# Layer-boundary normalisation: the third chunk's rate is read from PSUM in place, and the first drains, square sums and weight splits are reordered across the engines

A Trainium2 kernel in raw Bass, reviewed for correctness before it was run.

## The reference

~~~python
import math
import jax, jax.numpy as jnp
from jax import lax
import numpy as np
D_MODEL = 1024
BATCH = 1
SEQ = 256
DEPTH = 2
DEC_BATCH = 1
DEC_SEQ = 1024
PAST_LEN = 128
HEAD_DIM = 64
D_MIX = D_MODEL
D_DIL = 3 * D_MIX // 8
D_NA = D_MIX // 4
D_CONV = D_MIX - D_DIL - D_NA
N_DIL_HEADS = D_DIL // HEAD_DIM
N_NA_HEADS = D_NA // HEAD_DIM
D_IN = 3 * D_MIX
CONV_WIDTH = 3
DIL_BRANCHES = ((128, 1), (512, 4), (2048, 16))
DIL_BLOCK = 128
GRID_W = 64
NA_ROWS = 8
NA_COLS = 16
NA_COL_BLOCK = 16
NA_KEY_COLS = 32
ROPE_THETA = 10000.0
D_FF = -(-8 * D_MODEL // (3 * 256)) * 256
RMS_EPS = 1e-6
kernel_name = 'hybrid_bidir_conv_dilated_natten_encoder'
def rmsnorm(x, g):
    xf = x.astype(jnp.float32)
    y = xf * lax.rsqrt(jnp.mean(xf * xf, axis=-1, keepdims=True) + RMS_EPS)
    return (y * g.astype(jnp.float32)).astype(x.dtype)
def rope(x, pos):
    hd = x.shape[-1]
    inv = 1.0 / (ROPE_THETA ** (jnp.arange(0, hd, 2, dtype=jnp.float32) / hd))
    ang = pos[:, None] * inv[None, :]
    cos = jnp.cos(ang)[None, :, None, :]
    sin = jnp.sin(ang)[None, :, None, :]
    x1, x2 = jnp.split(x.astype(jnp.float32), 2, axis=-1)
    out = jnp.concatenate([x1 * cos - x2 * sin, x1 * sin + x2 * cos], axis=-1)
    return out.astype(x.dtype)
def masked_softmax(scores, mask):
    s = jnp.where(mask, scores, -jnp.inf)
    lse = jax.nn.logsumexp(s, axis=-1, keepdims=True)
    return jnp.exp(s - lse), lse[..., 0]
def dilated_branch(q, k, v, window, dilation):
    b, h, s, hd = q.shape
    half = window // (2 * dilation)
    L = s // dilation
    qb = math.gcd(L, DIL_BLOCK)
    nb = L // qb
    klen = qb + 2 * half
    def residues(t):
        return t.reshape(b, h, L, dilation, hd).swapaxes(2, 3)
    qr = residues(q).reshape(b, h, dilation, nb, qb, hd)
    pad = ((0, 0), (0, 0), (0, 0), (half, half), (0, 0))
    kp = jnp.pad(residues(k), pad)
    vp = jnp.pad(residues(v), pad)
    blk = np.arange(nb)
    kk = np.arange(klen)
    qq = np.arange(qb)
    idx = blk[:, None] * qb + kk[None, :]
    kw = kp[:, :, :, idx, :]
    vw = vp[:, :, :, idx, :]
    scores = jnp.einsum('bhrnqe,bhrnke->bhrnqk', qr, kw,
                        preferred_element_type=jnp.float32) * (hd ** -0.5)
    off = kk[None, :] - half - qq[:, None]
    key_pos = idx - half
    mask = (np.abs(off) <= half)[None] & ((key_pos >= 0) & (key_pos < L))[:, None, :]
    p, lse = masked_softmax(scores, mask)
    out = jnp.einsum('bhrnqk,bhrnke->bhrnqe', p.astype(v.dtype), vw,
                     preferred_element_type=jnp.float32)
    out = out.reshape(b, h, dilation, L, hd).swapaxes(2, 3).reshape(b, h, s, hd)
    lse = lse.reshape(b, h, dilation, L).swapaxes(2, 3).reshape(b, h, s)
    return out, lse
def dilated_attention(q, k, v):
    outs, lses = [], []
    for window, dilation in DIL_BRANCHES:
        o, l = dilated_branch(q, k, v, window, dilation)
        outs.append(o)
        lses.append(l)
    w = jax.nn.softmax(jnp.stack(lses, axis=0), axis=0)
    return jnp.einsum('gbhs,gbhse->bhse', w, jnp.stack(outs, axis=0))
def neighbourhood_attention(q, k, v, rpb):
    b, h, s, hd = q.shape
    rows = s // GRID_W
    wr = min(NA_ROWS, rows)
    ncb = GRID_W // NA_COL_BLOCK
    nk = wr * NA_KEY_COLS
    r = np.arange(rows)
    row_start = np.clip(r - wr // 2, 0, rows - wr)
    key_rows = row_start[:, None] + np.arange(wr)
    c0 = np.arange(ncb) * NA_COL_BLOCK
    kc0 = np.clip(c0 - NA_COLS // 2, 0, GRID_W - NA_KEY_COLS)
    key_cols = kc0[:, None] + np.arange(NA_KEY_COLS)
    key_idx = (key_rows[:, None, :, None] * GRID_W
               + key_cols[None, :, None, :]).reshape(rows, ncb, nk)
    kg = k[:, :, key_idx, :]
    vg = v[:, :, key_idx, :]
    qg = q.reshape(b, h, rows, ncb, NA_COL_BLOCK, hd)
    scores = jnp.einsum('bhrcqe,bhrcke->bhrcqk', qg, kg,
                        preferred_element_type=jnp.float32) * (hd ** -0.5)
    qc = c0[:, None] + np.arange(NA_COL_BLOCK)
    col_start = np.clip(qc - NA_COLS // 2, 0, GRID_W - NA_COLS)
    kcol = np.broadcast_to(key_cols[:, None, :], (ncb, wr, NA_KEY_COLS)).reshape(ncb, nk)
    col_ok = (kcol[:, None, :] >= col_start[:, :, None]) & (kcol[:, None, :] < col_start[:, :, None] + NA_COLS)
    drow = np.broadcast_to(key_rows[:, :, None] - r[:, None, None], (rows, wr, NA_KEY_COLS)).reshape(rows, nk)
    dcol = kcol[:, None, :] - qc[:, :, None]
    ri = drow + NA_ROWS - 1
    ci = np.clip(dcol + NA_COLS - 1, 0, 2 * NA_COLS - 2)
    bias = rpb[:, ri[:, None, None, :], ci[None, :, :, :]]
    scores = scores + bias[None].astype(jnp.float32)
    p, _ = masked_softmax(scores, col_ok)
    out = jnp.einsum('bhrcqk,bhrcke->bhrcqe', p.astype(v.dtype), vg,
                     preferred_element_type=jnp.float32)
    return out.reshape(b, h, s, hd)
def short_conv_mixer(gate_b, gate_c, h_in, conv_w):
    u = gate_c * h_in
    conv = lax.conv_general_dilated(
        u, conv_w[:, None, :].astype(u.dtype), window_strides=(1,),
        padding=((CONV_WIDTH // 2, CONV_WIDTH // 2),),
        dimension_numbers=('NWC', 'WIO', 'NWC'), feature_group_count=u.shape[-1])
    return gate_b * conv
def encoder_layer(x, g_pre_mix, w_in, conv_w, rpb, w_out, g_post_mix,
                  g_pre_ffn, w_gate, w_up, w_down, g_post_ffn):
    b, s, _ = x.shape
    hn = rmsnorm(x, g_pre_mix)
    proj = hn @ w_in
    sizes = [D_DIL] * 3 + [D_NA] * 3 + [D_CONV] * 3
    cuts = list(np.cumsum(sizes)[:-1])
    q_d, k_d, v_d, q_n, k_n, v_n, gate_b, gate_c, h_in = jnp.split(proj, cuts, axis=-1)
    pos = jnp.arange(s, dtype=jnp.float32)
    heads = lambda t, n: t.reshape(b, s, n, HEAD_DIM)
    to_bhsd = lambda t: t.transpose(0, 2, 1, 3)
    qd = to_bhsd(rope(heads(q_d, N_DIL_HEADS), pos))
    kd = to_bhsd(rope(heads(k_d, N_DIL_HEADS), pos))
    vd = to_bhsd(heads(v_d, N_DIL_HEADS))
    y_dil = dilated_attention(qd, kd, vd).astype(x.dtype)
    y_dil = y_dil.transpose(0, 2, 1, 3).reshape(b, s, D_DIL)
    qn = to_bhsd(heads(q_n, N_NA_HEADS))
    kn = to_bhsd(heads(k_n, N_NA_HEADS))
    vn = to_bhsd(heads(v_n, N_NA_HEADS))
    y_na = neighbourhood_attention(qn, kn, vn, rpb).astype(x.dtype)
    y_na = y_na.transpose(0, 2, 1, 3).reshape(b, s, D_NA)
    y_conv = short_conv_mixer(gate_b, gate_c, h_in, conv_w)
    mixed = jnp.concatenate([y_dil, y_na, y_conv], axis=-1) @ w_out
    x = x + rmsnorm(mixed, g_post_mix)
    hf = rmsnorm(x, g_pre_ffn)
    f = (jax.nn.silu(hf @ w_gate) * (hf @ w_up)) @ w_down
    return x + rmsnorm(f, g_post_ffn)
def setup_inputs(seed: int = 0) -> dict:
    key = jax.random.key(seed)
    ks = jax.random.split(key, 14)
    nrm = lambda k, shape, scale: jax.random.normal(k, shape, jnp.float32) * scale
    gain = lambda k: 1.0 + 0.05 * jax.random.normal(k, (DEPTH, D_MODEL), jnp.float32)
    return {
        'x_prompt': nrm(ks[0], (BATCH, SEQ, D_MODEL), 1.0),
        'x_sample': nrm(ks[1], (DEC_BATCH, DEC_SEQ, D_MODEL), 1.0),
        'g_pre_mix': gain(ks[2]),
        'w_in': nrm(ks[3], (DEPTH, D_MODEL, D_IN), D_MODEL ** -0.5),
        'conv_w': nrm(ks[4], (DEPTH, CONV_WIDTH, D_CONV), CONV_WIDTH ** -0.5),
        'rpb': nrm(ks[5], (DEPTH, N_NA_HEADS, 2 * NA_ROWS - 1, 2 * NA_COLS - 1), 0.2),
        'w_out': nrm(ks[6], (DEPTH, D_MIX, D_MODEL), D_MIX ** -0.5),
        'g_post_mix': gain(ks[7]),
        'g_pre_ffn': gain(ks[8]),
        'w_gate': nrm(ks[9], (DEPTH, D_MODEL, D_FF), D_MODEL ** -0.5),
        'w_up': nrm(ks[10], (DEPTH, D_MODEL, D_FF), D_MODEL ** -0.5),
        'w_down': nrm(ks[11], (DEPTH, D_FF, D_MODEL), D_FF ** -0.5),
        'g_post_ffn': gain(ks[12]),
    }
def reference(x_prompt, x_sample, g_pre_mix, w_in, conv_w, rpb, w_out, g_post_mix,
              g_pre_ffn, w_gate, w_up, w_down, g_post_ffn):
    y_prompt = x_prompt
    y_sample = x_sample
    for l in range(DEPTH):
        y_prompt = encoder_layer(y_prompt, g_pre_mix[l], w_in[l], conv_w[l], rpb[l], w_out[l],
                                 g_post_mix[l], g_pre_ffn[l], w_gate[l], w_up[l], w_down[l],
                                 g_post_ffn[l])
        y_sample = encoder_layer(y_sample, g_pre_mix[l], w_in[l], conv_w[l], rpb[l], w_out[l],
                                 g_post_mix[l], g_pre_ffn[l], w_gate[l], w_up[l], w_down[l],
                                 g_post_ffn[l])
    return (y_prompt, y_sample)
_drawn_inputs = setup_inputs
def setup_inputs(seed=0):
    import zlib
    import numpy as np
    out = dict(_drawn_inputs(seed))
    spreads = {}
    factors = {}
    for name, (base, spread) in spreads.items():
        noise = np.random.default_rng([zlib.crc32(name.encode()), seed]).standard_normal(out[name].shape)
        drawn = base * np.exp(spread * noise) if base else spread * noise
        out[name] = __import__('jax').numpy.asarray(drawn.astype(out[name].dtype))
    for name, factor in factors.items():
        out[name] = (out[name] * factor).astype(out[name].dtype)
    return out
~~~

## The kernel before

This version passed the check below.

Parts that the change does not touch are left out, as marked.

~~~python
from contextlib import ExitStack
import numpy as np
import concourse.bass as bass
from concourse import mybir
F32 = mybir.dt.float32
F32R = mybir.dt.float32r
ALU = mybir.AluOpType
ACT = mybir.ActivationFunctionType
P = 128
DEPTH = 2
D = 1024
KT = D // P
S_SAMPLE, S_PROMPT = 1024, 256
T = S_SAMPLE + S_PROMPT
CHUNKS = ((0, 512), (512, 512), (1024, 256))
NCH = len(CHUNKS)
OCHUNKS = ((0, 384), (384, 384), (768, 256), (1024, 256))
NOC = len(OCHUNKS)
TILES = T // P
HD = 64
D_DIL, D_NA, D_CONV = 384, 256, 384
D_IN = 3 * D
D_FF = 2816
FT = D_FF // P
GRID_W, NA_ROWS, NA_COLS = 64, 8, 16
EPS = 1e-6
SCRATCH = 256
MASKED = -1e30
SCALE = HD ** -0.5
TOP = 229247
DIL_UNITS = [(i, h, 3 * (i // 4), 6) for i in range(8) for h in range(2)] + \
            [(i, h, 8, 2) for i in (8, 9) for h in range(2)]
STEP = 4
HALF_S = S_SAMPLE // 2
# ... lines 35 to 42 left out
NA_UNITS = [(i, h) + na_keys(i) for i in range(TILES) for h in range(2)]
NU = len(DIL_UNITS)
NP = NU // 2
BLOCKS = 5
DIL = (0, 1, 2)
LAST = 4
MIXED_ORDER = (0, 1, 2, 3, 5, 6, 7, LAST)
MIXED_PIECES = ((0, 2), (2, 4), (5, 7), (7, 8), (LAST, LAST + 1))
V_TILES = ((0, 0, (0, 1, 2, 3)), (1, 0, (4, 5, 6, 7)), (3, 0, (8, 9)))
V_STEPPED = ((2, 0, ((0, 1), (1, 1), (2, 1), (3, 1))), (6, 0, ((0, 0), (1, 0))), (6, 2 * P, ((2, 0), (3, 0))))
FILL_BANK = 7
Y_BANK = 6
COVER_BANKS = (5, 4, FILL_BANK)
SUM_BANK = 7
WARM = 16
CONV_AT = (1, 513, S_SAMPLE + 2)
AHEAD = 9
VISITS = [(u, (0,)) for u in range(AHEAD)] + [(u, (0, 1)) for u in range(AHEAD, FT)] + \
         [(u, (1,)) for u in range(AHEAD)]
NV = len(VISITS)
TURNS = [(v, u, g) for v, (u, gs) in enumerate(VISITS) for g in gs]
NT = len(TURNS)
PRODUCTS = ("A11", "S2", "A12", "S3", "S1", "A22", "S4")
NPR = len(PRODUCTS)
BLOCK = {"A21": 0, "S3": 0, "A11": 1, "A12": 2, "A22": 3, "S4": 4, "S1": 5, "S2": 6}
OPERAND = {"A11": "B11", "A12": "B21", "A22": "T4", "S4": "B22", "S1": "T1", "S3": "T3", "S2": "T2"}
SUMS = ("S1", "S2", "S3", "S4")
FORD = list(range(AHEAD, FT)) + list(range(AHEAD))
END = 9
PARTS = [(s, s, FORD[2 * s:2 * s + 2]) for s in range(END)] + [(END, END, FORD[18:20]), (END, END + 1, FORD[20:22])]
HOME = (1, 0, 2, 1, 0, 2, 1, 0, 2, 1, 0)
OUT_ORDER = (tuple(range(KT)),) * 3 + (tuple(reversed(range(KT))),)
NEEDS = (0, 1, 1, 2)
# ... lines 76 to 81 left out
NEAR = HALF_S + P
LOG_STEPPED = (P + 3 + NEAR, P + 3 + NEAR + P)
LOG_PROMPT = LOG_STEPPED[1] + P
NLOG = LOG_PROMPT + 3 * P
# ... lines 86 to 103 left out
COVER = (("c", 0), ("b", 0), ("h", 1), ("b", 1), ("c", 2))
FILL = ((("h", 0), ("k", 1), ("q", 1), ("v", 1)),
# ... lines 106 to 109 left out
FILL_FROM = (0, 0, 1, 1, 1)
FILL_WIDTH = ((2, 2, 1) * 4, (2, 2, 1) * 4, (2,) * 9, (2,) * 9, (3,) * 6)
# ... lines 112 to 126 left out
SLOT, WEIGHTS = {}, []
# ... lines 128 to 138 left out
NSLOT = 14
SPLIT_BESIDE = ({0: ("k", 1), 4: ("q", 1), 6: ("v", 1), 8: ("b", 0), 11: ("k", 2), 16: ("q", 2)},
# ... lines 141 to 144 left out
SPLIT = Numbered(WEIGHTS)
# ... lines 146 to 152 left out
def first_block(L):
    return [(L, part, 0, c) for c in range(NCH) for part in "kqv"]
def down(L, s, c):
    return [(L, "d", s, c, nb) for nb in range(KT)]
def groups():
    order = first_block(0)
    for L in range(DEPTH):
# ... lines 160 to 162 left out
        for s in range(END + 1):
            for c in range(NCH):
                order += down(L, s, c)
        if L + 1 < DEPTH:
            order += first_block(L + 1)
    return order
GROUP = Numbered(groups())
DN = [g for g in GROUP if g[1] == "d"]
DN_AT = {g: n for n, g in enumerate(DN)}
OUT = [g for g in GROUP if g[1] == "o"]
OUT_AT = {g: n for n, g in enumerate(OUT)}
YO_DONE = Numbered(OUT)
ACC_DONE = Numbered(DN)
HH_DONE = Numbered([(L, f) for L in range(DEPTH) for f in FORD])
HL_DONE = Numbered([(L, f) for L in range(DEPTH) for f in FORD])
TURN = Numbered([(L, t) for L in range(DEPTH) for t in range(NT)])
VISIT = Numbered([(L, v) for L in range(DEPTH) for v in range(NV)])
# ... lines 180 to 186 left out
DRAIN = Numbered(drains())
ROPED = [g for g in DRAIN if g[1] in "kq" and g[2] in DIL]
SINE, COSINE, ROPE = Numbered(ROPED), Numbered(ROPED), Numbered(ROPED)
# ... lines 190 to 192 left out
SWAP = [Numbered([key for key in ROPED if beside(key) == own]) for own in (False, True)]
CONVS = [(L, j, c) for L in range(DEPTH) for j in range(3) for c in range(NCH)]
SCALED_C, SCALED_Y = Numbered(CONVS), Numbered(CONVS)
SPLITS = [(L, p, b, c) for L in range(DEPTH) for b in range(BLOCKS) for c in range(NCH) for p in "kq"]
STACK_HI, STACK_LO = Numbered(SPLITS), Numbered(SPLITS)
EVENTS = [(-1, "x", c) for c in range(NCH)]
for L in range(DEPTH):
    EVENTS += [(2 * L, k[0], int(k[1])) for k in ("y0", "x0", "y1", "x1", "y2", "y3", "x2", "x3")]
    EVENTS += [(2 * L + 1, "y", c) for c in range(NCH)]
    if L + 1 < DEPTH:
        EVENTS += [(2 * L + 1, "x", c) for c in range(NCH)]
SUMMED, MEANT, INVERTED, SPREAD = (Numbered(EVENTS) for _ in range(4))
IN_PLACE = [(2 * L + 1, "y", c) for L in range(DEPTH - 1) for c in (0, 1)]
RSTD = Numbered([event for event in EVENTS if event not in IN_PLACE])
def sum_bank(event):
    return Y_BANK if event in IN_PLACE and event[2] == 1 else SUM_BANK
def sum_bank_before(event):
    same = [ev for ev in EVENTS if sum_bank(ev) == sum_bank(event)]
    at = same.index(event)
# ... lines 212 to 232 left out
SQUARE_PACE = {1: (0, 0, 3, 3, 2, 0, 0, 0), 2: (0, 0, 0, 2, 2, 2, 2, 0)}
FOLDED = (2, 3)
# ... lines 235 to 237 left out
def squares():
    order = sum((eight(-1, "x", c) for c in range(NCH)), [])
    for L in range(DEPTH):
        e = 2 * L
# ... lines 242 to 250 left out
SQUARE = Numbered(squares())
ON_VECTOR = [(-1, "x", 0), (-1, "x", 1)] + [(2 * L + 1, "x", 1) for L in range(DEPTH - 1)]
DIRECT = [(e, "x", 2) for e in range(-1, 2 * DEPTH - 1, 2)] + [(2 * L + 1, "y", 1) for L in range(DEPTH)] + \
         [(2 * L, kind, c) for L in range(DEPTH) for kind, c in (("x", 1), ("y", 3), ("x", 3))]
ALONE = (2 * DEPTH - 1, "y", 2)
ADD = Numbered([q for q in SQUARE if folded(q[:3]) and q[3] == 7 or not folded(q[:3]) and q[3] and q[:3] not in ON_VECTOR and q[:3] != ALONE and not (q[:3] in DIRECT and q[3] >= KT - 2)])
ADD_V = Numbered([q for q in SQUARE if q[3] and q[:3] in ON_VECTOR])
Z_STEPS = [(e, "x", c, k) for e in range(2 * DEPTH) for c in range(len(chunks_of(e))) for k in range(KT)]
Z_HALF = Numbered(Z_STEPS)
Z = Numbered(Z_STEPS)
XHI = Numbered([q for q in SQUARE if q[1] == "x" and q[0] % 2])
LOW_ON_VECTOR = [(2 * L + 1, "x", 1, k) for L in range(DEPTH - 1) for k in (5, 6, 7)]
XLO = Numbered([q for q in SQUARE if q[1] == "x" and q[0] % 2 and q[0] < 0] +
               [q for L in range(DEPTH - 1) for q in LOW_ON_VECTOR if q[0] == 2 * L + 1] +
               [q for q in SQUARE if q[1] == "x" and q[0] % 2 and q[0] > 0 and q[2] == 2])
XSCALED = Numbered([q for q in SQUARE if q[1] == "x" and q[0] % 2 and q[0] > 0 and q[2] < 2])
XLO_P = Numbered([q for q in SQUARE if q[1] == "x" and q[0] % 2 and q[0] > 0 and q[2] < 2 and q not in LOW_ON_VECTOR])
TP_BASE = [0]
for nb in range(DEPTH * BLOCKS):
    TP_BASE.append(TP_BASE[-1] + quad_starts(units_of(nb % BLOCKS))[-1])
V_BASE = [0]
for nb in range(DEPTH * BLOCKS):
    V_BASE.append(V_BASE[-1] + len(v_groups(nb % BLOCKS)))
MIX_ORDER = ("T1", "T2", "T4", "T3")
XNORM = Numbered([(L, c, k) for L in range(DEPTH) for c in range(NOC) for k in range(KT)])
MIXSUM = Numbered([(L, g, t) for L in range(DEPTH) for g in range(2) for t in MIX_ORDER])
SUM_ORDER = ("S1", "S3", "S2", "S4")
HIGH_ORDER = (("raw", "S3", "S4", "S1", "S2"),) + (("S1", "raw", "S3", "S2", "S4"),) * (NV - 1)
RAW_ORDER = ("A22", "A11", "A12")
LOW_V = ("S2", "S3", "S1")
EVENTS_OVER = 9
AFTER = {"B11": "T1", "B21": "T4", "B22": "T3", "T1": "T2", "T2": "T4", "T3": "T3", "T4": "T4"}
HIGH_OF = (("B11", "T2", "B21", "T3", "T1", "T4", "B22"), ("B11", "B21", "B22", "T1", "T2", "T4", "T3"))
CHI = Numbered([(L, g, k) for L in range(DEPTH) for g in range(2) for k in HIGH_OF[g]])
POOL_LOW = ((), ("B11", "B21", "T1", "T4", "B22"))
VECTOR_LOW = (("B11", "T2", "B21", "T3", "T1", "T4", "B22"), ("T2", "T3"))
CLO_P = Numbered([(L, g, k) for L in range(DEPTH) for g in range(2) for k in POOL_LOW[g]])
CLO_V = Numbered([(L, g, k) for L in range(DEPTH) for g in range(2) for k in VECTOR_LOW[g]])
ACC_AFTER = (((1, 2), (1, 3)), ((1, 4),), ((1, 5), (1, 6)), ((1, 7),), ((2, 0), (2, 1)),
             ((2, 2), (2, 3), (2, 4)), ((2, 5), (2, 6)), ((2, 7),))
MIXED = Numbered([(L, c, n) for L in range(DEPTH) for c in range(NOC) for n in range(len(MIXED_PIECES))])
def constants():
# ... lines 293 to 313 left out
    cmask = np.tile(np.where(ok, 0.0, MASKED).astype(f), (2, 1))
    eye_ones = np.concatenate([np.eye(P, dtype=f), np.ones((P, P), f)], 1)
    return np.ascontiguousarray(np.concatenate([cos128, sin128, log, cmask], 1)), eye_ones
def build(nc, xt, w_in, w_out, w_gu, w_down, gains, conv_w, rpb, tables, small, mixed,
          parked, hidden, out):
    with ExitStack() as ctx:
# ... lines 320 to 326 left out
        XH = [place(f"XH{c}", [P, KT, n], F32R) for c, (t0, n) in enumerate(CHUNKS)]
        x_at = at[0]
        XL = [place(f"XL{c}", [P, KT, n], F32R) for c, (t0, n) in enumerate(CHUNKS)]
        X = [place(f"X{c}", [P, KT, n], offset=x_at + KT * t0 * 4) for c, (t0, n) in enumerate(CHUNKS)]
        XS = [place(f"XS{c}", [P, KT, n], offset=x_at + KT * t0 * 4) for c, (t0, n) in enumerate(CHUNKS[:2])]
        SQA = place("SQA", [P, KT, CHUNKS[2][1]], offset=SCRATCH)
        RS = place("RS", [P, T])
        w_at = at[0]
        at[0] += 5 * 8192
        EYE = place("EYE", [P, 2 * P])
        ident, ones = EYE[:, 0:P], EYE[:, P:2 * P]
        G = place("G", [P, DEPTH * 4 * KT])
        EPSC = place("EPSC", [P, 1])
        TINY = place("TINY", [P, 8])
        RQ, HALF = TINY[:, 0:4], TINY[:, 4:8]
        RI = place("RI", [P, 4])
# ... lines 343 to 345 left out
        WH = [place(f"WH{s}", [P, KT, P], F32R, offset=o) for s, o in enumerate(slots)]
        WL = [place(f"WL{s}", [P, KT, P], F32R, offset=o + 4096) for s, o in enumerate(slots)]
        RAW = [place(f"RAW{s}", [P, KT, P], offset=o + 4096) for s, o in enumerate(slots)]
        QH = place("QH", [P, T], F32R, offset=base)
        QL = place("QL", [P, T], F32R, offset=base + 5120)
        KH = place("KH", [P, T], F32R, offset=base + 10240)
        KL = place("KL", [P, T], F32R, offset=base + 15360)
        V = place("V", [P, TILES, 2, P], F32R, offset=base + 20480)
        YB = place("YB", [P, T], offset=base + 30720)
        TC = place("TC", [P, T + 4], offset=base + 35840)
        PR = place("PR", [P, 2, 6 * P], offset=base + 40992)
        pt = (w_at + 4 * 8192, base + 51232)
        PT = [place(f"PT{i}", [P, 2, 6, P], F32R, offset=o) for i, o in enumerate(pt)]
        VS = [place(f"VS{i}", [P, n, 2, P], F32R, offset=o)
              for i, (n, o) in enumerate(((4, base + 47136), (2, w_at + 4 * 8192 + 6144), (2, base + 95872)))]
        RAW_OF = {part: place("R" + part, [P, T], offset=base + 57376 + 5120 * n)
                  for n, part in enumerate("kqv")}
        TA = place("TA", [P, T + 4], offset=base + 72736)
        SW = [place(f"SW{i}", [P, 512], offset=base + o) for i, o in enumerate((77888, 40992))]
        TAB = place("TAB", [P, 2 * T + NLOG], offset=base + 79936)
        COS, SIN, LOG = TAB[:, 0:T], TAB[:, T:2 * T], TAB[:, 2 * T:]
        CMASK = place("CMASK", [P, GRID_W], offset=base + 82080)
        EB = place("EB", [P, 2, 14, GRID_W], offset=base + 82976)
        IB = place("IB", [P, 2, 10, GRID_W], offset=base + 90176)
        STAT = place("STAT", [P, 16], offset=base + 97920)
        NM, SM, NM_NEAR, CW = STAT[:, 0:4], STAT[:, 4:8], STAT[:, 8:12], STAT[:, 12:15]
        YS = place("YS", [P, 2, P], offset=base + 97984)
        RC = place("RC", [P, 2, HD], offset=base + 99008)
        MH = [place(f"MH{c}", [P, KT, n], F32R, offset=SCRATCH + KT * t0 * 4) for c, (t0, n) in enumerate(OCHUNKS)]
        ML = [place(f"ML{c}", [P, KT, n], F32R, offset=x_at + KT * t0 * 4) for c, (t0, n) in enumerate(OCHUNKS)]
        MX = [place(f"MX{c}", [P, KT, n], offset=x_at + KT * t0 * 4) for c, (t0, n) in enumerate(OCHUNKS)]
        YO = [place(f"YO{c}", [P, KT, n], offset=base + KT * t0 * 4) for c, (t0, n) in enumerate(OCHUNKS)]
        ACC = [place(f"ACC{c}", [P, KT, n], offset=base + KT * t0 * 4) for c, (t0, n) in enumerate(CHUNKS)]
        SQ = {k: place(f"SQ{k}", [P, 2, 512], offset=base + o) for k, o in (("y", 40992), ("x", 45088))}
        SS = {k: place(f"SS{k}", [P, 512], offset=base + o) for k, o in (("y", 49184), ("x", 51232))}
        RT = [place(f"RT{i}", [P, 512], offset=base + 53280 + 2048 * i) for i in range(2)]
        OSQ = {k: place(f"OSQ{k}", [P, 2, 384], offset=base + o) for k, o in (("y", 40992), ("x", 47136))}
        OSS = [place(f"OSS{i}", [P, 384], offset=base + o) for i, o in enumerate((44064, 45600, 50208))]
        ORT = [place(f"ORT{i}", [P, 384], offset=base + 51744 + 1536 * i) for i in range(2)]
# ... lines 385 to 396 left out
        CF = [{k: place(f"CF{g}{k}", [P, 4, n], offset=o) for k, o in low_at[g].items()} for g, n in enumerate(widths)]
        CL = [{k: place(f"CL{g}{k}", [P, 4, n], F32R, offset=o) for k, o in low_at[g].items()} for g, n in enumerate(widths)]
        CH = [{k: place(f"CH{g}{k}", [P, 4, n], F32R, offset=o) for k, o in high_at[g].items()} for g, n in enumerate(widths)]
        wide = ((14592, SCRATCH), (28928, 43264))
        GH = [place(f"GH{i}", [P, 7, 4, P], F32R, offset=wide[i][0]) for i in range(2)]
        GL = [place(f"GL{i}", [P, 7, 4, P], F32R, offset=wide[i][1]) for i in range(2)]
        GR = [place(f"GR{i}", [P, 7, 4, P], offset=wide[i][1]) for i in range(2)]
        hh_at = (base + 77856, base + 57376, x_at)
        HH = [[place(f"HH{i}{t}", [P, T], F32R, offset=o + 5120 * t) for t in range(2)] for i, o in enumerate(hh_at)]
        HL = [[place(f"HL{i}{t}", [P, T], F32R, offset=o + 10240 + 5120 * t) for t in range(2)] for i, o in enumerate(hh_at)]
        HF = [[place(f"HF{i}{t}", [P, T], offset=o + 10240 + 5120 * t) for t in range(2)] for i, o in enumerate(hh_at)]
        PS = ctx.enter_context(nc.psum_tensor("PS", [P, 8, 512], F32))
        def sem(name):
            return ctx.enter_context(nc.semaphore(name))
# ... lines 411 to 585 left out
        def _(sp):
            views = {"k": w_in, "q": w_in, "v": w_in, "c": w_in, "h": w_in, "b": w_in, "o": w_out,
                     "d": w_down}
            def column(kind, i):
                if kind in "kqv":
                    part = "qkv".index(kind)
                    return part * 3 + i if i in DIL else 9 + part * 2 + i - 3
# ... lines 593 to 605 left out
            def swap(L, part, b, c):
                n = CHUNKS[c][1]
                key = (L, part, b, c)
                own = beside(key)
                sp.wait_ge(s_drained, DRAIN[key])
                at = SWAP[own].step(key) and SWAP[own][key]
                if at > 1:
                    sp.wait_ge(s_rope, ROPE[list(SWAP[own])[at - 2]])
                for q in range(4):
                    o = q ^ 1
                    sp.dma_start(SW[own][32 * o:32 * o + 32, 0:n], RAW_OF[part][32 * q:32 * q + 32, span(c)]) \
                        .then_inc(s_swap[own], 16)
            def residual(e, c):
                L = e // 2
                sp.wait_ge(s_group, GROUP[L, "d", END - 1, 2, KT - 1])
# ... lines 621 to 631 left out
            def residual_mixed(e, c):
                L = e // 2
                sp.wait_ge(s_group, GROUP[L, "o", OUT_ORDER[c][-1], c])
                for cc in range(NCH) if L else ():
                    sp.wait_ge(s_zst[cc], 16 * L)
                src = parked[1] if L else xt
# ... lines 638 to 807 left out
        def _(pool):
            def low(unit):
                s = SLOT[unit]
                pool.wait_ge(s_hi, SPLIT[unit])
                nc.gpsimd.tensor_tensor(WL[s][:, :, :], RAW[s][:, :, :], WH[s][:, :, :].bitcast(F32),
                                        ALU.subtract).then_inc(s_lo, 1)
            def add(e, kind, c, k):
                if k == 0 or (e, kind, c) in DIRECT and k >= KT - 2:
                    return
                n = chunks_of(e)[c][1]
                pool.wait_ge(s_sq, SQUARE[e, kind, c, k])
                if k > 1:
                    pool.wait_ge(s_add, ADD[e, kind, c, k - 1])
                into = sums(e, kind, c)[:, 0:n]
                nc.gpsimd.tensor_tensor(into, into, pair_of(e, kind, c)[:, k % 2, 0:n], ALU.add) \
                    .then_inc(s_add, ADD.step((e, kind, c, k)))
            def fold(e, c):
                kept = MX[c]
                pool.wait_ge(s_sq, SQUARE[e, "x", c, 7])
                nc.gpsimd.tensor_tensor(kept[:, 0:4, :], kept[:, 0:4, :], kept[:, 4:8, :], ALU.add) \
                    .then_inc(s_add, ADD.step((e, "x", c, 7)))
            def invert(e, kind, c):
                nj = chunks_of(e)[c][1] // P
                pool.wait_ge(s_meant, MEANT[e, kind, c])
                nc.gpsimd.tensor_tensor(RI[:, 0:nj], RQ[:, 0:nj], HALF[:, 0:nj], ALU.pow) \
                    .then_inc(s_inverted, INVERTED.step((e, kind, c)))
            def raw_low(L, v, name):
                m = BLOCK[name]
                pool.wait_ge(s_whi, high_weights(L, v, "raw"))
                pool.wait_ge(s_wsum, summed_weights(L, v, {"A22": "S1", "A11": "S2", "A12": "S4"}[name]))
                nc.gpsimd.tensor_tensor(GL[v % 2][:, m, :, :], GR[v % 2][:, m, :, :],
                                        GH[v % 2][:, m, :, :].bitcast(F32), ALU.subtract).then_inc(s_wlo_raw, 1)
            def weight_sum_low(L, v):
                m = BLOCK["S4"]
                pool.wait_ge(s_whi, high_weights(L, v, "S4"))
                pool.wait_ge(s_wsum, summed_weights(L, v, "S4"))
                nc.gpsimd.tensor_tensor(GL[v % 2][:, m, :, :], GR[v % 2][:, m, :, :],
                                        GH[v % 2][:, m, :, :].bitcast(F32), ALU.subtract).then_inc(s_wlo_s4, 1)
            def hidden2(L, t):
                n = widths[TURNS[t][2]]
                pool.wait_ge(s_up2, TURN[L, t])
                pool.wait_ge(s_silu2, TURN[L, t])
                nc.gpsimd.tensor_tensor(U2T[t % 2][:, 0:n], U2T[t % 2][:, 0:n], U3T[t % 2][:, 0:n], ALU.mult) \
                    .then_inc(s_hid2, 1)
            def combination_low(L, g, name):
                pool.wait_ge(s_chi, CHI[L, g, name])
                pool.wait_ge(s_mixsum, MIXSUM[L, g, AFTER[name]])
                nc.gpsimd.tensor_tensor(CL[g][name][:, :, :], CF[g][name][:, :, :], CH[g][name][:, :, :].bitcast(F32),
                                        ALU.subtract).then_inc(s_clo_p, CLO_P.step((L, g, name)))
            def stream_low(e, c, k):
                key = (e, "x", c, k)
                pool.wait_ge(s_xh, XHI[key])
                nc.gpsimd.tensor_tensor(XL[c][:, k, :], XS[c][:, k, :], XH[c][:, k, :].bitcast(F32), ALU.subtract) \
                    .then_inc(s_xl_p, XLO_P.step(key))
            def scale_gate(L, j):
                for c in range(NCH):
                    pool.wait_ge(s_drained, DRAIN[L, "c", j, c])
                    nc.gpsimd.tensor_tensor(TA[:, span(c)], TA[:, span(c)], RS[:, span(c)], ALU.mult) \
                        .then_inc(s_scaled_c, SCALED_C.step((L, j, c)))
            def scale_taps(L, j):
                pool.wait_ge(s_tap, 3 * (3 * L + j + 1))
                for c in range(NCH):
                    own = TA[:, CONV_AT[c] - 1:CONV_AT[c] - 1 + CHUNKS[c][1]]
                    nc.gpsimd.tensor_tensor(own, own, RS[:, span(c)], ALU.mult) \
                        .then_inc(s_scaled_y, SCALED_Y.step((L, j, c)))
            def spread_inverse(pair):
                pool.wait_ge(s_inverse, pair + 1)
                if pair:
                    pool.wait_ge(s_rb, pair)
                a = 2 * (pair % 2)
                nc.gpsimd.tensor_copy(RC[:, :, :], SM[:, a:a + 2].unsqueeze(2).to_broadcast([P, 2, HD])) \
                    .then_inc(s_recip, 1)
            def mixed_low(L, c, m):
                b0, b1 = MIXED_PIECES[m]
                pool.wait_ge(s_mhi, MIXED[L, c, m])
                src = YB[:, ospan(c)] if b0 == LAST else conv_mixed(c) if b1 == KT else MX[c][:, b0:b1, :]
                dst, high_part = ML[c][:, b0:b1, :], MH[c][:, b0:b1, :]
# ... lines 885 to 887 left out
            nc.gpsimd.memset(HALF[:, :], -0.5).then_inc(s_half, 1)
            pool.wait_ge(s_half, 1)
            for c in range(NCH):
                for k in range(KT) if c == 2 else ():
                    add(-1, "x", c, k)
                invert(-1, "x", c)
            pool.wait_ge(s_lo, SPLIT[0, "v", 0])
            low((0, "c", 0))
            low((0, "h", 0))
            for L in range(DEPTH):
# ... lines 898 to 913 left out
                for c in range(NOC):
                    new = 0
                    for i in range(KT):
# ... lines 917 to 928 left out
                        if c == 0 and 1 <= i < 4:
                            low((L, "o", 4 + i))
                        if c == 0:
                            mixed_low(L, 1 + i // 5, i % 5)
# ... lines 933 to 939 left out
                for t, (v, _, g) in enumerate(TURNS):
# ... lines 941 to 952 left out
                    if t in (NT - 3, NT - 2):
                        low((L, "d", PARTS[0][2][t - NT + 3]))
                for part in range(1, len(PARTS)):
                    for f in PARTS[part][2]:
                        low((L, "d", f))
                e = 2 * L + 1
                more_layers = L + 1 < DEPTH
                for part in "kqv" if more_layers else ():
                    low((L + 1, part, 0))
                for k in range(KT):
                    add(e, "y", 0, k)
                invert(e, "y", 0)
                if more_layers:
# ... lines 966 to 975 left out
                    invert(e, "y", 2)
                    for k in range(2, 5):
                        stream_low(e, 1, k)
                    for k in range(KT):
                        add(e, "x", 0, k)
                    invert(e, "x", 0)
                    pool.wait_ge(s_addv, ADD_V[e, "x", 1, KT - 1])
                    low((L + 1, "c", 0))
                    for k in range(4):
                        add(e, "x", 2, k)
                    invert(e, "x", 1)
                    for k in range(4, KT):
                        add(e, "x", 2, k)
                    invert(e, "x", 2)
                    low((L + 1, "h", 0))
                else:
                    for k in range(KT):
                        add(e, "y", 1, k)
                    invert(e, "y", 1)
                    invert(e, "y", 2)
        @block.scalar
        def _(act):
# ... lines 998 to 1002 left out
            def square(src, e, kind, c, k):
# ... lines 1004 to 1013 left out
                nc.scalar.activation(dst, src, ACT.Square).then_inc(s_sq, SQUARE.step((e, kind, c, k)))
            def mean(e, kind, c):
                act.wait_ge(s_sumd, SUMMED[e, kind, c])
                nj = chunks_of(e)[c][1] // P
# ... lines 1018 to 1021 left out
                nc.scalar.activation(RQ[:, 0:nj], PS[:, sum_bank((e, kind, c)), 0:nj], ACT.Identity, scale=1.0 / D,
                                     bias=EPSC[:, 0:1]).then_inc(s_meant, MEANT.step((e, kind, c)))
            def keep(e, kind, c):
                n = chunks_of(e)[c][1]
                act.wait_ge(s_spread, SPREAD[e, kind, c])
# ... lines 1027 to 1211 left out
            for L in range(DEPTH):
# ... lines 1213 to 1290 left out
                for t, (v, _, g) in enumerate(TURNS):
# ... lines 1292 to 1297 left out
                    if t in (4, 6):
                        mean(e, "x", t // 2)
                    for name in HIGH_ORDER[1][:2] if prepare else ():
                        weight_high(L, v + 1, name)
                    for name in HIGH_ORDER[1][2:] if prepare else ():
                        weight_high(L, v + 1, name)
                    if t == 0:
                        keep(e, "y", 3)
                    if t in (4, 6):
                        keep(e, "x", t // 2)
                    for name in HIGH_AT.get(t, ()):
                        combination_high(L, 1, name)
# ... lines 1310 to 1321 left out
                more_layers = L + 1 < DEPTH
                for part in "kqv" if more_layers else ():
                    high((L + 1, part, 0))
                for k in range(KT):
                    square_acc(L, 0, k)
                square_acc(L, 1, 0)
                square_acc(L, 1, 1)
                mean(e, "y", 0)
                if not more_layers:
                    keep(e, "y", 0)
                for k in range(KT):
                    if more_layers:
# ... lines 1334 to 1338 left out
                    if k == 4:
                        mean(e, "y", 1)
                    if k == 5 and not more_layers:
                        keep(e, "y", 1)
                if more_layers:
                    for k in range(KT):
                        scaled(e, 1, k)
                        new_high(e, 1, k)
                        if k == 2:
                            mean(e, "y", 2)
                        if k == 5:
                            keep(e, "y", 2)
                    for k in range(KT):
                        square_new(e, 0, k)
                        if k >= 2:
                            new_high(e, 2, k - 2)
                    high((L + 1, "c", 0))
                    for k in (KT - 2, KT - 1):
                        new_high(e, 2, k)
                    mean(e, "x", 0)
                    high((L + 1, "h", 0))
                    for k in range(KT):
                        square_new(e, 1, k)
                        if k == 4:
                            keep(e, "x", 0)
                    for k in range(KT):
                        square_new(e, 2, k)
                        if k == 3:
                            mean(e, "x", 1)
                    keep(e, "x", 1)
                else:
                    mean(e, "y", 2)
                    keep(e, "y", 2)
        @block.vector
        def _(dve):
            def add_square(e, kind, c, k):
                n = CHUNKS[c][1]
                dve.wait_ge(s_sq, SQUARE[e, kind, c, k])
                if k > 1:
                    dve.wait_ge(s_addv, ADD_V[e, kind, c, k - 1])
                into = sums(e, kind, c)[:, 0:n]
                nc.vector.tensor_tensor(into, into, pair_of(e, kind, c)[:, k % 2, 0:n], ALU.add).then_inc(s_addv, ADD_V.step((e, kind, c, k)))
            def step(e, c, k):
                Y = (YO if even(e) else ACC)[c]
                if (e, "y", c) in IN_PLACE:
                    dve.wait_ge(s_spread, SPREAD[e, "y", c])
                    rate = PS[:, sum_bank((e, "y", c)), 0:chunks_of(e)[c][1]]
# ... lines 1386 to 1440 left out
            def weight_sum(L, v, name):
                R = GR[v % 2]
# ... lines 1443 to 1512 left out
            def first_low(c):
                for k in range(KT):
                    key = (-1, "x", c, k)
                    dve.wait_ge(s_xh, XHI[key])
                    nc.vector.scalar_tensor_tensor(XL[c][:, k, :], ACC[c][:, k, :], next_gain(-1, k),
                                                   XH[c][:, k, :].bitcast(F32), ALU.mult,
                                                   ALU.subtract).then_inc(s_xl, XLO.step(key))
            def drain(L, part, i, c):
                key = (L, part, i, c)
                if part == "k" and i == 0:
# ... lines 1523 to 1548 left out
            def rope(L, part, b, c):
# ... lines 1550 to 1563 left out
                nc.vector.tensor_tensor(raw, raw, sw, ALU.add).then_inc(s_rope, ROPE.step(key))
            def low(L, part, b, c):
                key = (L, part, b, c)
                dve.wait_ge(s_stack_hi, STACK_HI[key])
# ... lines 1568 to 1704 left out
            for k in range(1, KT):
                add_square(-1, "x", 0, k)
            first_low(1)
            first_low(2)
            for k in range(1, KT):
                add_square(-1, "x", 1, k)
            for L in range(DEPTH):
                for c in range(2):
                    for part in ("kqv" if L == 0 else "" if c else "qv"):
                        drain(L, part, 0, c)
                    rope(L, "k", 0, c)
                    for part in "kqv" if L and c == 0 else ():
                        drain(L, part, 0, 1)
                    if c:
                        low(L, "k", 0, 0)
                        low(L, "q", 0, 0)
                    for part in "kqv" if L and c else ():
                        drain(L, part, 0, 2)
                    rope(L, "q", 0, c)
                for part in "kqv" if L == 0 else ():
                    drain(L, part, 0, 2)
                low(L, "k", 0, 1)
                low(L, "q", 0, 1)
                for b in range(BLOCKS):
                    nb = BLOCKS * L + b
                    steps = fill_steps(L, b)
                    cover = cover_groups(L, b)
                    if b == LAST:
                        masked_biases(L, 1, 0)
                        masked_biases(L, 1, 1)
                        inner_biases(L, 1)
                    drain(*cover[0])
                    split_v(nb, slice(0, 4))
                    drain(*cover[1])
                    if b == 0:
                        dve.wait_ge(s_sq, SQUARE[2 * L - 1, "x", 2, KT - 1])
# ... lines 1741 to 1745 left out
                    def more(u):
                        if steps[u][2] == KT:
                            drain(*steps[u][0])
                        if (b, u) in ((0, 0), (0, 1)):
                            rope(L, "kq"[u], 0, 2)
                        if u and steps[u - 1][2] == KT and steps[u - 1][0] in ROPE:
                            rope(*steps[u - 1][0])
                        if (b, u) == (0, 3):
                            low(L, "k", 0, 2)
                            low(L, "q", 0, 2)
                        if b == 0 and 5 <= u < 8:
                            tap(L, 0, u - 5)
# ... lines 1758 to 1765 left out
                        if b != LAST and u == 18:
                            low(L, "k", b + 1, 0)
                            low(L, "q", b + 1, 0)
                        if b != LAST and u == 19:
                            low(L, "k", b + 1, 1)
                            low(L, "q", b + 1, 1)
                            low(L, "k", b + 1, 2)
                            low(L, "q", b + 1, 2)
# ... lines 1774 to 1849 left out
                for s in range(END):
                    for c in range(NCH):
                        for k in range(KT):
                            accumulate(L, s, c, k)
# ... lines 1854 to 1872 left out
                    if more_layers and c == 1:
                        for k in range(5, KT):
                            split_low(e, 1, k)
                if more_layers:
                    for k in range(KT):
                        stream_low(e, 2, k)
                    for k in range(1, KT):
                        add_square(e, "x", 1, k)
                    drain(L + 1, "k", 0, 0)
        @block.tensor
        def _(pe):
            def products(out, wh, wl, xh, xl, first, last, reopened=False):
                nc.tensor.matmul(out, wh, xh, start=first, stop=False, skip_group_check=reopened)
                nc.tensor.matmul(out, wh, xl, start=False, stop=False, skip_group_check=reopened)
                return nc.tensor.matmul(out, wl, xh, start=False, stop=last, skip_group_check=reopened)
            def tiles(key, ts, order=tuple(range(KT))):
                c, s = key[3], SLOT[key[:3]]
                n, high, low = (OCHUNKS[c][1], MH, ML) if key[1] == "o" else (CHUNKS[c][1], XH, XL)
                out = PS[:, bank_of(*key), 0:n]
                for t in ts:
                    k = order[t]
                    last = products(out, WH[s][:, k, :], WL[s][:, k, :], high[c][:, k, :], low[c][:, k, :],
                                    t == 0, t == KT - 1)
                if t == KT - 1:
# ... lines 1897 to 1899 left out
            def sum_squares(e, kind, c):
# ... lines 1901 to 1910 left out
                at, before = sum_bank((e, kind, c)), sum_bank_before((e, kind, c))
                if before in IN_PLACE:
                    pe.wait_ge(s_zh, Z_HALF[before[0], "x", before[2], KT - 1])
                elif before:
# ... lines 1915 to 1933 left out
            def first_projection(L, part, c, event=None, total=None):
                key = (L, part, 0, c)
                n = 3 * c + "kqv".index(part)
                pe.wait_ge(s_lo, SPLIT[L, part, 0])
                if n >= 7:
                    drained((L, "kqv"[n - 7], 0, 0))
                elif L and n < 6:
                    pe.wait_ge(s_acc, ACC_DONE[max((d for d in DN if d[0] == L - 1 and bank_of(*d) == n), key=DN_AT.get)])
# ... lines 1942 to 2221 left out
EVENT_AT = {(0, "A11"): ("sum", ("y", 3)), (0, "S1"): ("spread", ("y", 3)), (3, "S4"): ("sum", ("x", 2)),
            (4, "S3"): ("spread", ("x", 2)), (5, "S4"): ("sum", ("x", 3)), (6, "S3"): ("spread", ("x", 3))}
HIGH_AT = {7: ("B11", "B21", "B22"), 8: ("T1", "T2", "T4", "T3")}
POOL_LOW_AT = {8: ("B11", "B21"), 9: ("T1", "T4", "B22")}
# ... lines 2226 to 2235 left out
def kernel(x_prompt, x_sample, g_pre_mix, w_in, conv_w, rpb, w_out, g_post_mix,
# ... lines 2237 to 2259 left out
    args = [nc.dram_tensor(k, v.shape, F32, kind="ExternalInput").ap() for k, v in arrays.items()]
    mixed = nc.dram_tensor("mixed", [KT, P, T], F32, kind="Internal").ap()
    parked = [nc.dram_tensor(f"parked{i}", [P, KT, T], F32, kind="Internal").ap() for i in range(2)]
    hidden = nc.dram_tensor("hidden", [FT, P, T], F32, kind="Internal").ap()
    out = nc.dram_tensor("out", [P, KT, T], F32, kind="ExternalOutput").ap()
# ... lines 2265 to 2270 left out
~~~

## The change

At the boundary between layers the third chunk's post-FFN normalisation rate is now used by the vector engine straight from its PSUM bank, as for the first two chunks, so the scalar engine no longer copies it out. The vector engine drains the next layer's first k, q and v projections in the middle of the square sums for chunk 1 instead of after them. The scalar engine's means and copies, and one weight split on the pool engine, move to places where they hold up less work. A new wait on the DMA queue keeps the q rotation's swap behind the last of those square sums.

~~~diff
--- before.py
+++ after.py
@@ -201,9 +201,9 @@
     EVENTS += [(2 * L + 1, "y", c) for c in range(NCH)]
     if L + 1 < DEPTH:
         EVENTS += [(2 * L + 1, "x", c) for c in range(NCH)]
 SUMMED, MEANT, INVERTED, SPREAD = (Numbered(EVENTS) for _ in range(4))
-IN_PLACE = [(2 * L + 1, "y", c) for L in range(DEPTH - 1) for c in (0, 1)]
+IN_PLACE = [(2 * L + 1, "y", c) for L in range(DEPTH - 1) for c in range(NCH)]
 RSTD = Numbered([event for event in EVENTS if event not in IN_PLACE])
 def sum_bank(event):
     return Y_BANK if event in IN_PLACE and event[2] == 1 else SUM_BANK
 def sum_bank_before(event):
@@ -610,8 +610,10 @@
                 sp.wait_ge(s_drained, DRAIN[key])
                 at = SWAP[own].step(key) and SWAP[own][key]
                 if at > 1:
                     sp.wait_ge(s_rope, ROPE[list(SWAP[own])[at - 2]])
+                if L and key == (L, "q", 0, 0):
+                    sp.wait_ge(s_addv, ADD_V[2 * L - 1, "x", 1, KT - 1])
                 for q in range(4):
                     o = q ^ 1
                     sp.dma_start(SW[own][32 * o:32 * o + 32, 0:n], RAW_OF[part][32 * q:32 * q + 32, span(c)]) \
                         .then_inc(s_swap[own], 16)
@@ -978,15 +980,14 @@
                         stream_low(e, 1, k)
                     for k in range(KT):
                         add(e, "x", 0, k)
                     invert(e, "x", 0)
-                    pool.wait_ge(s_addv, ADD_V[e, "x", 1, KT - 1])
-                    low((L + 1, "c", 0))
-                    for k in range(4):
+                    for k in range(3):
                         add(e, "x", 2, k)
                     invert(e, "x", 1)
-                    for k in range(4, KT):
+                    for k in range(3, KT):
                         add(e, "x", 2, k)
+                    low((L + 1, "c", 0))
                     invert(e, "x", 2)
                     low((L + 1, "h", 0))
                 else:
                     for k in range(KT):
@@ -1345,28 +1346,28 @@
                         scaled(e, 1, k)
                         new_high(e, 1, k)
                         if k == 2:
                             mean(e, "y", 2)
-                        if k == 5:
-                            keep(e, "y", 2)
                     for k in range(KT):
                         square_new(e, 0, k)
                         if k >= 2:
                             new_high(e, 2, k - 2)
                     high((L + 1, "c", 0))
                     for k in (KT - 2, KT - 1):
                         new_high(e, 2, k)
-                    mean(e, "x", 0)
                     high((L + 1, "h", 0))
                     for k in range(KT):
                         square_new(e, 1, k)
+                        if k == 2:
+                            mean(e, "x", 0)
                         if k == 4:
                             keep(e, "x", 0)
                     for k in range(KT):
                         square_new(e, 2, k)
-                        if k == 3:
+                        if k == 2:
                             mean(e, "x", 1)
-                    keep(e, "x", 1)
+                        if k == 4:
+                            keep(e, "x", 1)
                 else:
                     mean(e, "y", 2)
                     keep(e, "y", 2)
         @block.vector
@@ -1709,9 +1710,9 @@
             for k in range(1, KT):
                 add_square(-1, "x", 1, k)
             for L in range(DEPTH):
                 for c in range(2):
-                    for part in ("kqv" if L == 0 else "" if c else "qv"):
+                    for part in "kqv" if L == 0 else "":
                         drain(L, part, 0, c)
                     rope(L, "k", 0, c)
                     for part in "kqv" if L and c == 0 else ():
                         drain(L, part, 0, 1)
@@ -1875,11 +1876,14 @@
                             split_low(e, 1, k)
                 if more_layers:
                     for k in range(KT):
                         stream_low(e, 2, k)
-                    for k in range(1, KT):
+                    for k in range(1, 5):
                         add_square(e, "x", 1, k)
-                    drain(L + 1, "k", 0, 0)
+                    for part in "kqv":
+                        drain(L + 1, part, 0, 0)
+                    for k in range(5, KT):
+                        add_square(e, "x", 1, k)
         @block.tensor
         def _(pe):
             def products(out, wh, wl, xh, xl, first, last, reopened=False):
                 nc.tensor.matmul(out, wh, xh, start=first, stop=False, skip_group_check=reopened)
~~~

## The check

The check is the build for the chip, then a run in the instruction-level simulator with its race detector on. The run must end, and the outputs must be finite and agree with the reference within bounds. The ways it can end:

A. it passes
B. a data race: two accesses to the same memory (SBUF, PSUM or DRAM) that nothing orders, a PSUM bank conflict among them
C. a semaphore race: a wait that different increments can meet, or an increment or clear that is not ordered with a wait and can change what the wait sees
D. deadlock or hang: instructions wait on each other for ever, whether the build finds the cycle, the simulator stops, or the run times out
E. NaN or inf turns up in an output or on the way
F. wrong values: finite, but they differ from the reference by more than the check allows
G. a read of memory that was never written or still holds another tile's data, or an access out of bounds
H. the build refuses the kernel: no space, an operand or instruction that the hardware rules do not allow, or a check of the builder such as low-precision accumulation
I. the chip stops the program with an error

## The review, before the run

Only `L = 0` has `more_layers`, so the boundary runs once, with e = 1.

**Bank 7.** `IN_PLACE` gains (1,"y",2). `sum_bank` still gives `Y_BANK` only for `event[2] == 1`, so y2 stays in bank 7.
- The vector engine takes `rate = PS[...]` after `s_spread`.
- The next writer is the sum of (1,"x",0). Its `before` is (1,"y",2), so it waits for `Z_HALF[1,"x",2,7]`, the last read of the rate.
- The scalar engine's next read of the bank, `mean(e,"x",0)`, waits for that sum. No two engines meet in bank 7.

**Deadlock through that wait.** The c = 2 steps need the spread of y2, which precedes the x0 sum in the same bank. They also need residual data and the chunk-1 splits. None of these visibly needs the tensor engine past the x0 sum.

**Counts.** `RSTD` drops (1,"y",2) and `keep(e,"y",2)` is removed with it. Means stay y2, x0, x1; splits stay c then h; `ADD_V` stays 1..7. Layer 1 drains stay k, q, v of chunk 0, then chunk 1. The loop's `"kqv" if L == 0 else ""` drops exactly the drains that moved, so none is repeated.

**Order lost with the keep.** The vector engine used to learn scalar progress from `s_rstd`. It still learns it through spread, inverse and `mean(e,"y",2)`, which follows every square of ACC2. `RQ` and `RI` reuse is ordered through the next sum, because the tensor engine runs in order.

**Vector adds split around the drains.** Pairs alternate on `k % 2`, so square 3 should need add 1, square 4 add 2, and square 7 add 5.
- The drains should need the x0 rate in `RS`, whose keep follows square 4. That needs only add 2, and adds 1 to 4 precede the drains.
- Squares 5 and 6 need adds 3 and 4. Square 7 then waits for add 5, after the drains.
- The drains need the chunk-0 projections, which come early. The x1 sum waits for add 7, and no drain of chunk 0 needs that sum. There is no cycle.

**Pool order.** Adds 1 and 2 of x2 come first, then `invert(e,"x",1)`, then adds 3 to 5.
- The scalar engine does squares 0 to 2, the x1 mean, squares 3 and 4, then the x1 keep.
- Square 4 needs add 2, which precedes the inverse. Add 3 needs square 3, which precedes the keep. Both sides advance.
- The dropped `s_addv` wait protected no memory: `WL` lies over `RAW`, which is already loaded, and `WH` was written before the chunk-1 squares. The tensor engine needs c only after the first block.

**Least trusted place: the swap buffers.** `SW[1]` at base+40992 lies on `SQ["y"]` (40992 to 45088), which plausibly holds the x1 pairs.
- The q drain now precedes adds 5 to 7, so an unguarded swap could overwrite a live pair. The new wait for `ADD_V[1,"x",1,7]` closes this for q and for every later swap on that in-order queue.
- The k swap has no such wait. It is safe if `beside` sends it to `SW[0]` (77888 to 79936), which overlaps finished `HH[0]`. `beside` is not shown. Two buffers, with q beside k, fit the rope order and the guard on q alone.
- The new wait cannot hang: adds 5 to 7 need scalar squares, the x0 rate in `RS` and projections whose weights are already loaded, and none of these needs the swap.

**RAW buffers.** q and v of chunk 0 land at 62496 and 67616, over `HH[1]` and `HL[1]`. Their projection groups follow all down products on the tensor engine, so those reads are finished.

**High of h before the x0 mean.** The old order already required this load before the chunk-1 squares, so it cannot depend on the drains or the swaps.

**Numerics.** The same fp32 rate is used without the copy. The step takes one PSUM operand, as in chunks 0 and 1.

Chances: A 83, B 7, C 1, D 5, E 1, F 1, G 1, H 1, I 0.

Forecast: A

## The result

The version passed the check.

## An earlier try

An earlier version of this change failed with a data race:

~~~text
RaceCondition: Single-core race (core 0)
WRITE(SW1_127) without proper synchronization with prior op READ(SQy_154) which is DVE instruction #1882, but this WRITE is only synchronized with DVE instructions through #1879. The current op is SDMA packets on HWDGE queue of SP (qSPDynamicHW) engines 0,1,2,3,4,5,6,7,8,9,10,11,12,13,14,15 (#353 on engine 0).
Prior Instruction I-11709 : DVE TensorTensor wait:S[addv]>=19 out=[dt.float32@SSy_156_set:[[512, 128], [1, 512]]] in=[dt.float32@SSy_156_set:[[512, 128], [1, 512]], dt.float32@SQy_154_set:[[1024, 128], [1, 512]]] op=AluOpType.add  update:S[addv]++1
Current Instruction I-921 :  SP DMACopy wait:S[rope]>=4 out=[dt.float32@SW1_127_set+16384:[[512, 32], [1, 512]]] in=[dt.float32@Rq_123_set:[[1280, 32], [1, 512]]] queue=qSPDynamicHW mode=Copy oob_is_err=True cce_op=AluOpType.bypass single_packet=False ant_dge_precooked=False  update:S[swap1]+=16
~~~

From that version to this one:

~~~diff
--- before.py
+++ after.py
@@ -605,18 +605,20 @@
                 sp.dma_start(LOG, tables[:, 2 * T:2 * T + NLOG]).then_inc(s_log, 16)
             def swap(L, part, b, c):
                 n = CHUNKS[c][1]
                 key = (L, part, b, c)
                 own = beside(key)
                 sp.wait_ge(s_drained, DRAIN[key])
                 at = SWAP[own].step(key) and SWAP[own][key]
                 if at > 1:
                     sp.wait_ge(s_rope, ROPE[list(SWAP[own])[at - 2]])
+                if L and key == (L, "q", 0, 0):
+                    sp.wait_ge(s_addv, ADD_V[2 * L - 1, "x", 1, KT - 1])
                 for q in range(4):
                     o = q ^ 1
                     sp.dma_start(SW[own][32 * o:32 * o + 32, 0:n], RAW_OF[part][32 * q:32 * q + 32, span(c)]) \
                         .then_inc(s_swap[own], 16)
             def residual(e, c):
                 L = e // 2
                 sp.wait_ge(s_group, GROUP[L, "d", END - 1, 2, KT - 1])
                 for cc in range(NOC):
                     sp.wait_ge(s_zo[cc], 16 * (L + 1))
@@ -973,25 +975,24 @@
                             invert(e, "y", 1)
                     for k in range(2):
                         stream_low(e, 1, k)
                     invert(e, "y", 2)
                     for k in range(2, 5):
                         stream_low(e, 1, k)
                     for k in range(KT):
                         add(e, "x", 0, k)
                     invert(e, "x", 0)
-                    pool.wait_ge(s_addv, ADD_V[e, "x", 1, KT - 1])
-                    low((L + 1, "c", 0))
-                    for k in range(4):
+                    for k in range(3):
                         add(e, "x", 2, k)
                     invert(e, "x", 1)
-                    for k in range(4, KT):
+                    for k in range(3, KT):
                         add(e, "x", 2, k)
+                    low((L + 1, "c", 0))
                     invert(e, "x", 2)
                     low((L + 1, "h", 0))
                 else:
                     for k in range(KT):
                         add(e, "y", 1, k)
                     invert(e, "y", 1)
                     invert(e, "y", 2)
         @block.scalar
         def _(act):
@@ -1347,29 +1348,31 @@
                         if k == 2:
                             mean(e, "y", 2)
                     for k in range(KT):
                         square_new(e, 0, k)
                         if k >= 2:
                             new_high(e, 2, k - 2)
                     high((L + 1, "c", 0))
                     for k in (KT - 2, KT - 1):
                         new_high(e, 2, k)
-                    mean(e, "x", 0)
                     high((L + 1, "h", 0))
                     for k in range(KT):
                         square_new(e, 1, k)
+                        if k == 2:
+                            mean(e, "x", 0)
                         if k == 4:
                             keep(e, "x", 0)
                     for k in range(KT):
                         square_new(e, 2, k)
-                        if k == 3:
+                        if k == 2:
                             mean(e, "x", 1)
-                    keep(e, "x", 1)
+                        if k == 4:
+                            keep(e, "x", 1)
                 else:
                     mean(e, "y", 2)
                     keep(e, "y", 2)
         @block.vector
         def _(dve):
             def add_square(e, kind, c, k):
                 n = CHUNKS[c][1]
                 dve.wait_ge(s_sq, SQUARE[e, kind, c, k])
                 if k > 1:
~~~

## Which parts matter

Each of these was run through the same check:

- the change without its part at lines 205 to 205 (from `IN_PLACE = [(2 * L + 1, "y", c) for L in range(DEPTH - 1) for c in (0,`) of the kernel before: was refused by the build ("AssertionError: ((1, 'x', 0), 13, 12) /   line 997, in build: @block.scalar /   line 1363, in _: keep(e, "x", 0)")
- the change without its part at lines 614 to 989 (from `for q in range(4):`) of the kernel before: failed with a data race ("RaceCondition: Single-core race (core 0) / WRITE(SW1_127) without proper synchronization with prior op READ(SQy_154) which is DVE instruction #1882, but this WRITE is only synchronized with DVE instructions through #1879. The current op is SDMA packets on HWDGE queue of SP (qSPDynamicHW) engines 0,1,2,3,4,5,6,7,8,9,10,11,12,13,14,15 (#353 on engine 0). / Prior Instruction I-11709 : DVE TensorTensor wait:S[addv]>=19 out=[dt.float32@SSy_156_set:[[512, 128], [1, 512]]] in=[dt.float32@SSy_156_set:[[512, 128], [1, 512]], dt.float32@SQy_154_set:[[1024, 128], [")
- the change without its part at lines 1713 to 1881 (from `for part in ("kqv" if L == 0 else "" if c else "qv"):`) of the kernel before: passed the check

## Why

Only layer 0 has a layer after it, so the changed boundary runs once, with e = 1.

**Swap buffer over the square pairs.** `SW[1]` is `[P, 512]` at base+40992, which is 2048 bytes, 40992 to 43040. `SQ["y"]` is `[P, 2, 512]` at the same address, so `SW[1]` covers exactly half 0 of the pair. `add_square` reads `[:, k % 2, 0:n]`, so after the drains only the add for k = 6 still reads half 0.

The earlier try names that add. `ADD_V` counts 14 adds for the first two chunks, and add k waits for 14 + k - 1, so `wait:S[addv]>=19` is k = 6. The write into `SW1` comes from `Rq`. It was synchronised only through DVE #1879 while the add was #1882. This fits a wait on the q drain alone, followed by the v drain, add 5 and add 6.

The new `sp.wait_ge(s_addv, ADD_V[2 * L - 1, "x", 1, KT - 1])` waits for 21. Add 7 waits for add 6 by `ADD_V[e, kind, c, k - 1]`, and each add waits for its square. So the count also puts every read of half 0, and the scalar write of square 6, before the swap.

The run without the part at lines 614 to 989 fails with the same race. That part and the earlier try's difference both also contain the pool reordering, so no run removes the wait alone. The race is between the SP queue and the vector engine, though, and the wait is the only printed line there that ties the swap to adds 5 to 7.

With the vector reordering left out, all seven adds precede the drains, and that version passes. Moving the q drain, on which the swap waits, ahead of adds 5 to 7 is what made the wait necessary.

**The rate left in bank 7.** Chunk 2's event joins `IN_PLACE`. In `sum_squares` the event (1,"x",0) then has `before` equal to (1,"y",2) and takes the branch `pe.wait_ge(s_zh, Z_HALF[before[0], "x", before[2], KT - 1])`. The sum for (1,"x",0) does not rewrite bank 7 until the vector engine has counted the last `Z_HALF` step of chunk 2. Before the change the branch already served (1,"y",2), which follows (1,"y",0) in bank 7.

**Counts.** `RSTD` excludes `IN_PLACE`, and `keep(e, "y", 2)` was removed on the same path. In `EVENTS` order the initial three and layer 0's eight make 11, so (1,"x",0) becomes number 12. Without the `IN_PLACE` line the build stopped with `((1, 'x', 0), 13, 12)` at `keep(e, "x", 0)`. The list and the removed call must change together.

**Adds around the drains.** `keep(e, "x", 0)` follows square 4 of chunk 1 on the scalar engine, and adds 1 to 4 precede the drains on the vector engine. If a drain needs that kept rate, and square 4 needs add 2 because the pair halves alternate, then drains placed straight after add 1 would close a cycle (not run). The lines that would prove both conditions are left out.

**Pool order.** For x2 the pool does adds 1 and 2, then `invert(e, "x", 1)`, then adds 3 to 5; `DIRECT` drops 6 and 7. The scalar engine takes the x1 mean after square 2 and the x1 keep after square 4. Had the first loop been `range(6)`, add 5 would come before the inverse and need square 5. On the scalar engine square 5 stands after the keep, which waits for the spread of that inverse. That would be a deadlock (not run).

**Not settled.** No run isolates the dropped pool wait before `low((L + 1, "c", 0))`, or the moved means and keeps, apart from the passing whole.

## On a chip

The check counts a PSUM bank conflict that nothing orders as a race. By the Trainium skill's page "PSUM — Partial Sum Buffer", an overlap of two engines in one bank and quadrant on the chip can give wrong data and status 1004, so the in-place read rests on the `s_spread` and `s_zh` waits and on the scalar engine's `s_sumd` wait before its next mean. No chip run is shown.

## The review in hindsight

The forecast was right. The deciding step was to name "the swap buffers" as the least trusted place, put `SW[1]` on `SQ["y"]`, and see that the hazard of "q drain now precedes adds 5 to 7" is closed by the new wait for `ADD_V[1,"x",1,7]`. The earlier try failed at exactly this overlap.

The step was right and can be narrowed. `SW[1]` spans 2048 bytes and covers only half 0 of the pair, so of adds 5 to 7 only the even one, k = 6, is exposed. The placements of `SW` and `SQ` show this.

The review left the k swap conditional on `beside`. The earlier try's report names only `Rq` going into `SW1`, and the passing run reports no race from a k swap.

The count check was also borne out. "`RSTD` drops (1,"y",2) and `keep(e,"y",2)` is removed with it" is the pairing whose loss stopped the build.

## What to carry to other kernels

When a consumer is moved ahead of other work on its engine, list the buffers that the work left behind still reads or writes, and find every DMA that the moved step now releases early. A DMA that overwrites one of those buffers and waits only for the moved step is not ordered after the remaining accesses, so check that it also waits for the completion of the last of them and that this count implies the others. When an event leaves a numbered list, remove its increment and find what waited for it in the same change, because every later number shifts by one.
